# A change to a kernel

A Trainium2 kernel in raw Bass. Each change is traced through the code before it is run; then its result is given, and at the end why.

## The inputs

From the reference program:

~~~python
D_MODEL = 2048
BATCH = 1
SEQ = 256
DEPTH = 4
N_MIXERS = 3
ROPE_THETA = 10000.0
EPS = 1e-6
NEG = -1e30
DA_QK_DIM = 128
DA_V_DIM = 2 * DA_QK_DIM
DA_HEADS = D_MODEL // DA_V_DIM
DA_WIDTH = DA_HEADS * DA_V_DIM
DA_QBLOCK = 128
DA_IN = 2 * DA_HEADS * DA_QK_DIM * 2 + DA_WIDTH + DA_WIDTH
SW_HEAD_DIM = 64
SW_Q_HEADS = D_MODEL // SW_HEAD_DIM
SW_KV_HEADS = SW_Q_HEADS // 8
SW_GROUP = SW_Q_HEADS // SW_KV_HEADS
SW_WIDTH = SW_Q_HEADS * SW_HEAD_DIM
WINDOW = 128
SW_IN = SW_WIDTH + 2 * SW_KV_HEADS * SW_HEAD_DIM + SW_WIDTH
ML_HEADS = 8
ML_V_DIM = D_MODEL // ML_HEADS
ML_QK_DIM = ML_V_DIM // 2
ML_WIDTH = ML_HEADS * ML_V_DIM
ML_CHUNK = 64
ML_IN = 2 * ML_HEADS * ML_QK_DIM + ML_WIDTH + ML_WIDTH + 2 * ML_HEADS + ML_WIDTH
N_A = (DEPTH + 2) // 3
N_B = (DEPTH + 1) // 3
N_C = DEPTH // 3
kernel_name = "hybrid_diffattn_swa_sink_mlstm_gated"
_drawn_inputs = setup_inputs
def setup_inputs(seed: int = 0) -> dict:
    key = jax.random.key(seed)
    ks = jax.random.split(key, 16)
    f32 = jnp.float32
    nrm = lambda k, shape, s: jax.random.normal(k, shape, f32) * s
    x = jax.random.normal(ks[0], (BATCH, SEQ, D_MODEL), f32)
    positions = jnp.broadcast_to(jnp.arange(SEQ, dtype=jnp.int32), (BATCH, SEQ))
    norm_g = 1.0 + nrm(ks[1], (DEPTH, D_MODEL), 0.02)
    final_g = 1.0 + nrm(ks[2], (D_MODEL,), 0.02)
    da_w_in = nrm(ks[3], (N_A, D_MODEL, DA_IN), D_MODEL ** -0.5)
    da_w_out = nrm(ks[4], (N_A, DA_WIDTH, D_MODEL), DA_WIDTH ** -0.5)
    da_lambda = nrm(ks[5], (N_A, 4, DA_QK_DIM), 0.1)
    da_subln_g = 1.0 + nrm(ks[6], (N_A, DA_V_DIM), 0.02)
    sw_w_in = nrm(ks[7], (N_B, D_MODEL, SW_IN), D_MODEL ** -0.5)
    sw_w_out = nrm(ks[8], (N_B, SW_WIDTH, D_MODEL), SW_WIDTH ** -0.5)
    sw_sinks = nrm(ks[9], (N_B, SW_Q_HEADS), 0.5)
    ml_w_in = nrm(ks[10], (N_C, D_MODEL, ML_IN), D_MODEL ** -0.5)
    ib = nrm(ks[11], (N_C, ML_HEADS), 0.1)
    fb = 3.0 + nrm(ks[12], (N_C, ML_HEADS), 0.5)
    ml_b_gates = jnp.concatenate([ib, fb], axis=-1)
    ml_w_out = nrm(ks[13], (N_C, ML_WIDTH, D_MODEL), ML_WIDTH ** -0.5)
    ml_norm_g = 1.0 + nrm(ks[14], (N_C, ML_V_DIM), 0.02)
    return {"x": x, "positions": positions, "norm_g": norm_g, "final_g": final_g,
            "da_w_in": da_w_in, "da_w_out": da_w_out, "da_lambda": da_lambda, "da_subln_g": da_subln_g,
            "sw_w_in": sw_w_in, "sw_w_out": sw_w_out, "sw_sinks": sw_sinks,
            "ml_w_in": ml_w_in, "ml_b_gates": ml_b_gates, "ml_w_out": ml_w_out, "ml_norm_g": ml_norm_g}
def setup_inputs(seed=0):
    import zlib
    import numpy as np
    out = dict(_drawn_inputs(seed))
    spreads = {}
    factors = {'final_g': 2.766, 'da_subln_g': 4.482, 'sw_sinks': 5.723, 'ml_norm_g': 8.0}
    for name, (base, spread) in spreads.items():
        noise = np.random.default_rng([zlib.crc32(name.encode()), seed]).standard_normal(out[name].shape)
        drawn = base * np.exp(spread * noise) if base else spread * noise
        out[name] = __import__('jax').numpy.asarray(drawn.astype(out[name].dtype))
    for name, factor in factors.items():
        out[name] = (out[name] * factor).astype(out[name].dtype)
    return out
~~~

## The kernel

This version passes the check below. Parts that the changes do not touch are left out, as marked.

~~~python
import math
from contextlib import ExitStack
import numpy as np
import concourse.bass as bass
from concourse import mybir
P = 128
F32 = mybir.dt.float32
F32R = mybir.dt.float32r
I32 = mybir.dt.int32
ALU = mybir.AluOpType
ACT = mybir.ActivationFunctionType
AX_X = mybir.AxisListType.X
D = 2048
S = 256
T = S // P
KC = D // P
JW = 512
PAIRS = KC // 2
RING = 8
LAG = 4
ITERS = 4
# ... lines 22 to 25 left out
LAYERS = [("da", 0), ("sw", 0), ("ml", 0), ("da", 1)]
NL = len(LAYERS)
HEAD_JOBS = {"da": 0, "sw": 1, "ml": 0}
ITER_JOBS = {"da": 4, "sw": 2, "ml": 4}
ITER_EMPTIED_BY = {"da": ["act", "act", "dve", "dve"], "sw": ["act", "dve"], "ml": ["act", "dve", "act", "dve"]}
OUT_JOBS = D // JW
BLK = 3 * P
OUT_ORDER = ([(0, p) for p in range(6)] + [(1, p) for p in range(6)] + [(0, 6), (0, 7), (1, 6), (1, 7)]
             + [(n, p) for n in (2, 3) for p in range(PAIRS)])
X_SUM, X_TURN, X_TOTAL, X_END = (18, 20, 27, 35), 33, 37, (14, 16, 24, 32)
X_WRITE, X_READ = (22, 24, 31, 39), (24, 26, 33, 41)
# ... lines 37 to 55 stand in the diff
    "x_sq":      ((0, 0, 8), (0, 0, 8), (0, 0, 8), (0, 0, 8)),
    "roped":     ((0, 0, 0), (0, 4, 0), (2, 2, 0), (0, 0, 0)),
    "k_hi":      ((0, 0, 0), (0, 0, 0), (4, 0, 0), (0, 0, 0)),
    "sink_set":  ((0, 0, 0), (0, 0, 0), (0, 1, 0), (0, 0, 0)),
    "v_staged":  ((0, 0, 0), (0, 0, 0), (0, 1, 0), (0, 0, 0)),
# ... lines 61 to 67 stand in the diff
    "g_scaled":  ((0, 0, 0), (0, 0, 0), (0, 2, 0), (0, 0, 0)),
    "x_turned":  ((0, 0, 0), (0, 0, 4), (0, 0, 3), (0, 0, 4)),
# ... lines 70 to 91 left out
KINDS = ("start", "da", "sw", "ml")
# ... lines 93 to 96 left out
        at, n = {}, 0
        for l, kind in enumerate(kinds):
# ... lines 99 to 108 left out
def in_iter(l, name, i, n):
    head, per, _ = _counts(l, name)
    return i * per + (BASE[name][l] + head + n)
def in_out(l, name, n):
    head, per, _ = _counts(l, name)
    return BASE[name][l] + head + per * ITERS + n
def _jobs():
    first, loop, out, by = [], [], [], []
    for kind, _ in LAYERS:
# ... lines 118 to 124 left out
JOB0, LOOP0, OUT0, EMPTIED_BY = _jobs()
# ... lines 126 to 139 left out
    def wait(self, but=0):
        self.eng.wait_ge(self.sem, self.more + self.n - but)
    def enter(self, i, per):
        self.at, self.per = self.n, per
# ... lines 144 to 152 left out
class Place:
    def __init__(self, l, phase, i, idx):
        self.l, self.kind, self.phase, self.i, self.idx = l, LAYERS[l][0], phase, i, idx
        self.period = PAIRS * ITER_JOBS[self.kind]
        self.first = isinstance(i, int)
        self.start = l == 0 and phase == "iter" and self.first
    def due(self, when):
        if self.phase == "iter" and when == self.idx:
            return self.i
        if self.phase == "iter" and when == self.idx + self.period and not self.first:
            return self.i - 1
        if self.phase == "out" and when == self.idx + self.period:
            return ITERS - 1
        return None
    def x_due(self, places):
        if self.phase == "out":
            return (self.l, places.index(self.idx)) if self.idx in places else None
        if self.phase == "iter" and not self.first or self.l == 0:
            return None
        at = PAIRS * OUT_JOBS + self.idx + (PAIRS * HEAD_JOBS[self.kind] if self.phase == "iter" else 0)
        return (self.l - 1, places.index(at)) if at in places else None
# ... lines 174 to 176 left out
    kind = LAYERS[l][0]
# ... lines 178 to 194 left out
def build(nc, x, positions, norm_g, final_g, da_w_in, da_w_out, da_lambda, da_subln_g, sw_w_in, sw_w_out,
          sw_sinks, ml_w_in, ml_b_gates, ml_w_out, ml_norm_g, freqs, out):
    ctx = ExitStack()
    with ctx:
        def sb(name, shape, dt=F32):
            return ctx.enter_context(nc.sbuf_tensor(name, shape, dt))
        def sem(name):
            return ctx.enter_context(nc.semaphore(name))
# ... lines 203 to 209 left out
        qs, gs = (sb(n, [P, T, JW]) for n in ("qs", "gs"))
        shared = sb("shared", [P, D])
        ks = shared[:, 0:T * JW].rearrange("p (t n) -> p t n", t=T)
# ... lines 213 to 217 left out
        th = sb("th", [P, T, JW])
# ... lines 219 to 230 left out
        rows = sb("rows", [P, P])
# ... lines 232 to 257 left out
        with ExitStack() as place:
            q0, k0 = (place.enter_context(nc.sbuf_tensor(n, [P, 4, P], F32)) for n in ("q0", "k0"))
            q1_hi, q1_lo = (place.enter_context(nc.sbuf_tensor(n, [P, 4, P], F32R)) for n in ("q1_hi", "q1_lo"))
            kT_hi, kT_lo = (place.enter_context(nc.sbuf_tensor(n, [P, 4, S], F32R)) for n in ("kT_hi", "kT_lo"))
# ... lines 262 to 265 left out
        picks, m_split = sb("picks", [P, 8, P], F32R), sb("m_split", [P, S], F32R)
        fold = sb("fold", [32, 16])
        k_groups = k_all[:].rearrange("p (c a) t x n -> p a c t x n", a=2)
        def k_part(half, a, x):
# ... lines 270 to 276 stand in the diff
        sw_p_hi, sw_p_lo = ([own, other[:, 0:2 * BLK].rearrange("p (h n) -> p h n", h=2)]
                            for own, other in ((p_hi, v_hi), (p_lo, v_lo)))
        v_both = v_hi[:, 2 * BLK:2 * BLK + 2 * P].rearrange("p (t n) -> p t n", t=T)
        th_rows = th[:].rearrange("p t (c n) -> p (t c) n", c=2)
        def q_part(hi, b, a):
            at = 64 * (a if hi else 1 - a)
            return q_split[at:at + 64].rearrange("p (b c a) n -> p b a c n", b=2, a=2)[:, b, a]
        def turned(b):
            return tp[b][:].rearrange("p (c n) -> p c n", c=2)
        def q_turned(b, a):
            return tp[b][64 * a:64 * a + 64, :].rearrange("p (c n) -> p c n", c=2)
        vs_row, gs_row = scr_flat[0:8], gs[0:8].rearrange("p t n -> p (t n)")
        o_blocks = scr_flat[:, 4 * BLK:4 * BLK + T * JW].rearrange("p (t j n) -> p t j n", t=T, j=4)
        o_dram = nc.dram_tensor("o_turning", (P, T * JW), F32, kind="Internal").ap()
# ... lines 291 to 296 stand in the diff
                    gs[:].rearrange("p t (j n) -> p t j n", j=4)]
        x_landed = [th, qs]
        def x_chunk(n, c):
# ... lines 300 to 305 stand in the diff
        RUN = T * (PAD + P)
# ... lines 307 to 309 left out
        def bank(name):
            return ctx.enter_context(nc.psum_tensor(name, [P, 512], F32))
        acc = [[bank(f"acc{b}{t}") for t in range(T)] for b in range(2)]
        tp = [bank(f"tp{b}") for b in range(2)]
        sc = [bank(f"sc{b}") for b in range(2)]
# ... lines 315 to 322 left out
        full = {n: sem(n + "_full") for n in ("tp_0", "tp_1", "sc_0", "sc_1")}
        free = {n: sem(n + "_free") for n in ("tp_0", "tp_1", "sc_0", "sc_1")}
        sig = {n: sem(n) for n in COUNTS if n not in full}
# ... lines 326 to 337 left out
        def wait_emptied(eng, l, j, i=0):
            who, value = emptied(l, j, i)
            eng.wait_ge(act_emptied if who == "act" else dve_emptied, value)
# ... lines 341 to 348 left out
        def _(sp):
# ... lines 350 to 366 left out
            def load_x0(c):
                cols = slice(S * c, S * c + S)
                sp.dma_start(xres[:, :, cols], x[0, :, cols].rearrange("(t p) n -> p t n", p=P)).then_inc(x0_in[c], 16)
            load_x0(0)
            def load_small():
                def small(dst, src):
                    sp.dma_start(dst, src).then_inc(small_in, 16)
# ... lines 374 to 376 left out
                small(scr_flat[:, 0:1024],
# ... lines 378 to 408 stand in the diff
                    s = q % PAIRS
# ... lines 410 to 417 stand in the diff
            def load(w, col, J, pair_of=0, also=None):
                for p in range(PAIRS):
                    s = p
                    sp.wait_ge(pairs_done, PAIRS * J + p + 1 - PAIRS)
                    rows_of = w[P * 2 * p:P * 2 * p + 2 * P, :].rearrange("(k p) n -> p k n", p=P)
                    if pair_of:
                        half = JW // 2
                        for a, arrived in enumerate((raw_half, raw_full)):
                            sp.dma_start(raw[:, 2 * s:2 * s + 2, half * a:half * a + half],
                                         rows_of[:, :, bass.ds(col + pair_of * a, half)]).then_inc(arrived[s], 16)
                    else:
                        sp.dma_start(raw[:, 2 * s:2 * s + 2, :], rows_of[:, :, bass.ds(col, JW)])\
                          .then_inc(raw_full[s], 16)
                    if also:
                        also(p)
            for l, (kind, n) in enumerate(LAYERS):
                w_in = {"da": da_w_in, "sw": sw_w_in, "ml": ml_w_in}[kind][n]
                w_out = {"da": da_w_out, "sw": sw_w_out, "ml": ml_w_out}[kind][n]
# ... lines 436 to 464 stand in the diff
                load_out(w_out, l)
            for t in range(T):
                rows_t = slice(P * t, P * t + P)
                sp.wait_ge(y_ready, 3 * t + 1)
                sp.dma_start(out[0, rows_t, 0:JW], xres[:, t, 0:JW]).then_inc(stored, 16)
                sp.wait_ge(y_act, 2 * t + 1)
                sp.dma_start(out[0, rows_t, JW:2 * JW], xres[:, t, JW:2 * JW]).then_inc(stored, 16)
                sp.wait_ge(y_ready, 3 * t + 3)
                sp.dma_start(out[0, rows_t, 3 * JW:], qs[:, t, :]).then_inc(stored, 16)
            sp.wait_ge(stored, 16 * 4 * T)
# ... lines 475 to 531 left out
        def _(act):
# ... lines 533 to 602 left out
            def v_evac(l, J, i, b, dst, heads=None):
                act.wait_ge(pairs_done, PAIRS * (J + 1))
                act.wait_ge(rstd_ready, 2 * l + 2)
                for t in range(T):
                    src = acc[b][t][:]
                    if heads:
                        src = src.rearrange("p (h n) -> p h n", h=heads)
# ... lines 610 to 617 left out
            def take(dst, name, b_ap, index):
                act.wait_ge(full[name], index + 1)
                act.activation(dst, b_ap, ACT.Copy).then_inc(free[name], 1)
            def exps(l, i, m, slot):
                scale = (128 if LAYERS[l][0] == "da" else 64) ** -0.5
                act.wait_ge(sig["neg_max"], in_iter(l, "neg_max", i, m + 1))
                for t in range(T):
                    cols = slice(0, P) if t == 0 else slice(P, BLK)
                    act.activation(scr[:, slot, cols], scr[:, slot, cols], ACT.Exp, bias=neg_max_t[:, slot, t:t + 1],
                                   scale=scale, accum_out=exp_sum[:, slot, t:t + 1]).then_inc(sig["exp_done"], 1)
            def squares(l, i, h, scale=None):
# ... lines 629 to 635 stand in the diff
                        act.wait_ge(sig["ssq_done"], value)
                    act.activation(junk_o[:], ml_values(h, t)[:, 0:S] if ml else sc[h][:, S * t:S * t + S], ACT.Square,
                                   scale=1.0 if scale is None else scale(h, t),
                                   accum_out=o_ss[:, h, t:t + 1]).then_inc(sig["ssq_done"], 1)
            def o_turned_hi(l, i):
                act.wait_ge(sig["o_moved"], in_iter(l, "o_moved", i, 16))
                for c in range(4):
                    dst = ot_hi[:, bass.ds(4 * i + c, 1), :].rearrange("p a (j n) -> p (a j) n", n=32)
                    act.activation(dst, o_chunk(c), ACT.Copy, scale=scale_col(l, c % 2)).then_inc(sig["t_hi"], 1)
            def side_da(w, l):
                def job(i, j):
                    return LOOP0[l] + 4 * i + j
                par = LOOP0[l] % 2
# ... lines 649 to 662 stand in the diff
                for m in range(4):
                    if (i := w.due(DA["softmax"] + m)) is not None:
# ... lines 665 to 671 stand in the diff
                        squares(l, i, h)
                if (i := w.due(DA["g_tanh"])) is not None:
# ... lines 674 to 676 left out
            def side_sw(w, l):
# ... lines 678 to 680 left out
                if (i := w.due(SW["v_stage"])) is not None:
                    wait_emptied(act, l, JOB0[l])
# ... lines 683 to 728 left out
            def side_ml(w, l):
# ... lines 730 to 732 left out
                if w.phase == "iter" and w.first:
                    if w.idx in (6, 7):
                        if w.idx == 7:
                            act.wait_ge(picks_ready, 1)
                        part = slice(0, P) if w.idx == 6 else slice(32, 40)
# ... lines 738 to 745 left out
                    if w.idx == 17:
                        act.wait_ge(full["tp_1"], in_head(l, "tp_1", 3))
                        act.activation(exp_nm[:], tp[1][:, 0:16].rearrange("p (t h) -> p t h", t=T), ACT.Exp, scale=-1.0)\
                           .then_inc(free["tp_1"], 1)
                    for n in range(4):
                        if w.idx == 17 + min(n, 2):
                            name = f"sc_{n % 2}"
                            take(wide[:, 2 * n:2 * n + 2, :], name, sc[n % 2][:], in_head(l, name, n // 2))
# ... lines 754 to 763 stand in the diff
                        act.activation(scr[:, h, :], scr[:, h, :], ACT.Exp, scale=-1.0).then_inc(sig["exp_done"], 1)
                for h in range(2):
                    if (i := w.due(ML["weigh"][h])) is not None:
                        act.wait_ge(sig["p_whole"], in_iter(l, "p_whole", i, h + 1))
                        act.activation(p_hi[:, h, :], scr[:, 2 + h, :], ACT.Copy).then_inc(sig["p_hi"], 1)
# ... lines 769 to 784 left out
            def pair(w, j0, i, j, p):
                J = j0 + ITER_JOBS[w.kind] * i
# ... lines 787 to 823 left out
        def _(pe):
            def fill_wait(name, index):
                if not isinstance(index, int) or index > 0:
                    pe.wait_ge(free[name], index)
# ... lines 828 to 839 left out
            def turn_eight(src, index):
                for b in range(2):
                    turn_four(src, index[b], b)
# ... lines 843 to 863 left out
            def mixed(h, index):
                name = f"sc_{h}"
                fill_wait(name, index)
                va, vb = ((da_v_hi[:, t, S * h:S * h + S], da_v_lo[:, t, S * h:S * h + S]) for t in range(T))
# ... lines 868 to 883 stand in the diff
                        three(s[:, P:BLK], q1_hi[:, m, :], q1_lo[:, m, :], kT_hi[:, m, :], kT_lo[:, m, :], True, True)\
                            .then_inc(full[name], 1)
# ... lines 886 to 896 stand in the diff
                if w.phase == "iter" and w.first and w.idx == SW["k_T"]:
                    pe.wait_ge(sig["roped"], in_head(l, "roped", 2))
                    fill_wait("sc_1", in_head(l, "sc_1", 0))
# ... lines 900 to 903 left out
                if (i := w.due(SW["q_T"])) is not None:
                    pe.wait_ge(sig["roped"], in_iter(l, "roped", i, 2))
                    turn_eight(lambda t: qs[:, t, :], [in_iter(l, f"tp_{b}", i, 0) for b in range(2)])
                for g in range(4):
                    if (i := w.due(SW["pv"][g])) is not None:
# ... lines 909 to 913 left out
                        hi, lo = sw_p_hi[g % 2], sw_p_lo[g % 2]
# ... lines 915 to 949 left out
            def gates(w, l):
# ... lines 951 to 975 left out
                for n in range(4):
                    if w.idx == 13 + n // 2 * 2:
# ... lines 978 to 981 left out
                        fill_wait(f"sc_{b}", in_head(l, f"sc_{b}", n // 2))
                        for c in range(2):
                            m = pe.matmul(sc[b][:, S * c:S * c + S], picks[:, 2 * n + c, :], m_split[:], start=True, stop=True)
                        m.then_inc(full[f"sc_{b}"], 1)
# ... lines 986 to 1008 stand in the diff
                        first.then_inc(full[f"sc_{h}"], 1)
                        last.then_inc(full[f"tp_{h}"], 1)
            sides = {"da": side_da, "sw": side_sw, "ml": side_ml}
            def inputs_ready(w, j, p):
                if w.start and j == 0:
                    pe.wait_ge(free[f"tp_{p % 2}"], in_out(-1, f"tp_{p % 2}", p // 2 + 1))
                    return
                for b in {0: (0, 1), 6: (0,), 7: (1,)}.get(p, ()):
                    name = f"tp_{b}"
                    if w.phase == "out" and j == 0 and w.kind == "sw":
                        pe.wait_ge(sig["ot_done"], in_iter(w.l, "ot_done", ITERS - 2 if p == 0 else ITERS - 1,
# ... lines 1020 to 1028 left out
            def pair(w, j0, i, j, p):
                J = j0 + ITER_JOBS[w.kind] * i
# ... lines 1031 to 1093 left out
        def _(dve):
# ... lines 1095 to 1177 left out
            def x_turned_lo(l, n):
                if l == NL - 1:
                    return
                if not x_on_pe(l, n):
                    dve.wait_ge(sig[f"x_moved_{n % 2}"], in_out(l, f"x_moved_{n % 2}", 16 * (n // 2 + 1)))
                    for c in range(4):
                        at = KC * (l + 1) + 4 * n + c
                        lo, hi = (buf[:, 4 * n + c, :].rearrange("p (j n) -> p j n", n=32)
# ... lines 1186 to 1189 left out
                    op.then_inc(sig["x_lo"], 1)
# ... lines 1191 to 1193 left out
            def x_half_turned_lo(l, n, b):
                at = KC * (l + 1) + 4 * n + 2 * b
                turned_lo(lambda c: xt_lo[:, 4 * n + c, :], lambda c: xt_hi[:, 4 * n + c, :].bitcast(F32), b, f"tp_{b}",
                          x_tp(l, n)[b], [gcol[:, at + c2:at + c2 + 1] for c2 in range(2)],
                          in_out(l, "t_hi", 4 * n + 2 * b))
            def o_turn(l, i, uses):
# ... lines 1200 to 1211 stand in the diff
                    lo, hi = (buf[:, bass.ds(4 * i + c, 1), :].rearrange("p a (j n) -> p (a j) n", n=32)
# ... lines 1213 to 1218 left out
            def sum_squares(l):
                dve.wait_ge(sig["x_sq"], in_out(l, "x_sq", 8))
# ... lines 1221 to 1294 left out
            def v_rest(l, i, b, hi, lo, heads=None):
                for t in range(T):
                    dve.wait_ge(sig["v_hi"], in_iter(l, "v_hi", i, t + 1))
                    src = acc[b][t][:]
                    if heads:
                        src = src.rearrange("p (h n) -> p h n", h=heads)
                    dve.scalar_tensor_tensor(lo[:, t], src, rstd[:, t:t + 1], hi[:, t].bitcast(F32), ALU.mult, ALU.subtract)\
                       .then_inc(dve_emptied, 1)
            def side_da(w, l):
                n_da = LAYERS[l][1]
                par = LOOP0[l] % 2
                for t in range(T):
                    if (i := w.due(DA["q_evac"] + t)) is not None:
                        wait_emptied(dve, l, LOOP0[l], i)
                        rope(qs, t, 4, 64, cos_a, sin_a, JW, in_iter(l, "roped", i, t))
# ... lines 1310 to 1325 stand in the diff
                for h in range(2):
                    if (i := w.due(DA["diff"][h])) is not None:
# ... lines 1328 to 1331 left out
                        blocks = (slice(0, P), slice(P, BLK))
# ... lines 1333 to 1340 left out
                if (i := w.due(DA["v_evac"])) is not None:
# ... lines 1342 to 1348 stand in the diff
                if (i := w.due(DA["gate"])) is not None:
                    gate(l, LOOP0[l] + 4 * i + 3, i, 1 - par)
# ... lines 1351 to 1460 left out
            def gates(w, l):
# ... lines 1462 to 1467 left out
                    dve.tensor_copy(gate_rows, tp[0][0:32, 0:S]).then_inc(free["tp_0"], 1)
# ... lines 1469 to 1490 left out
                    dve.tensor_copy(F_t[:].rearrange("p a b -> p (a b)"), tp[1][:, 0:24]).then_inc(free["tp_1"], 1)
# ... lines 1492 to 1499 left out
                    dve.tensor_copy(F_r[:], r[:, 1]).then_inc(free["tp_0"], 1)
                    dve.wait_ge(free["tp_0"], in_head(l, "tp_0", 2))
                    own.wait()
                for n in range(7):
                    if w.idx == 14 + n // 4:
                        step = 2 ** n
                        src, dst = (run_a, run_b) if n % 2 == 0 else (run_b, run_a)
# ... lines 1507 to 1512 left out
                if w.idx == 15:
                    src, dst = run_b, run_a
# ... lines 1515 to 1518 left out
                    hi, lo = (m_split[at:at + 8].rearrange("p (t n) -> p t n", t=T) for at in (0, 32))
                    dve.tensor_tensor(m_r[:], top, F_r[:], ALU.add).then_inc(gate_dve, 1)
                    chain(dve.tensor_copy(hi, top))
                    dve.tensor_tensor(lo, top, hi.bitcast(F32), ALU.subtract).then_inc(gate_dve, 1)
            to_view = scr_flat[:, 4 * BLK:4 * BLK + T * JW].rearrange("p (t n) -> p t n", t=T)
            def side_ml(w, l):
# ... lines 1525 to 1538 stand in the diff
                            dve.wait_ge(free[f"sc_{h}"], in_head(l, f"sc_{h}", 1))
                            dve.wait_ge(gate_dve, 4)
# ... lines 1541 to 1543 left out
                        head = 2 * i + h
# ... lines 1545 to 1565 left out
                if (i := w.due(ML["v_evac"])) is not None:
                    v_rest(l, i, 1 - par, ml_v_hi[:, :, :, 0:S], ml_v_lo[:, :, :, 0:S], heads=2)
# ... lines 1568 to 1574 stand in the diff
                    chain(dve.scalar_tensor_tensor(den_i[:], den_s[:], -1.0, den_s[:], ALU.mult, ALU.max))
# ... lines 1576 to 1582 left out
                if (i := w.due(ML["gate"])) is not None:
                    wait_emptied(dve, l, LOOP0[l] + 2, i)
# ... lines 1585 to 1689 left out
~~~

## The check

Each version is built for the chip and then run in the instruction-level simulator with its race detector on. The run must end, and the outputs must be finite and agree with the reference within bounds. A version can fail by a data race, a semaphore race, a deadlock, NaN or inf, wrong values, a read of memory that it has not written, or a refusal by the build. The simulator fills memory that was never written with NaN and refuses most reads of bytes that still belong to an earlier tile. The race detector takes semaphore waits and drains, with what follows from them, as order. Queue order serves between TensorE's matmuls and transposes, except in the row-tile case below; on another engine it does not order a compute instruction's write after an earlier compute instruction's read, whatever the distance. It also counts as data races, when nothing orders them, two engines on one PSUM bank and 32-partition quadrant, reads included; two matmuls from different row tiles of one tiling mode into one bank and quadrant; and two Pool instructions in which different Q7 cores both read or both write the same 16 partitions, the cores being counted from each operand's start partition. A wait on an engine's compute instruction covers its earlier compute instructions. Most reads of SBUF or PSUM bytes last written under another tensor's name are refused, padding included.

## Change 1, to the kernel above

~~~diff
--- before.py
+++ after.py
@@ -37,19 +37,19 @@
 X_SPLIT, X_SPLIT_PE = (24, 26, 33, 40), 37
 X_GAIN = (20, 22, 29)
 MOVED = {"da": 4, "sw": 3, "ml": 4}
-DA = dict(q_evac=11, q_T=10, q_copy=14, k_evac=19, k_T=18, k_copy=22, v_evac=27,
+DA = dict(q_evac=11, q_turn=12, q_write=19, q_read=21, q_copy=20, k_evac=19, k_T=18, k_copy=22, v_evac=27,
           score=20, softmax=24, diff=(26, 28), p_T=(24, 26), p_copy=(28, 30), pv=(27, 29), ssq=(31, 33),
-          g_tanh=35, gate=36, mix=37, o_write=42, o_read=44, o_split=43)
+          g_tanh=35, gate=36, mix=37, o_write=43, o_read=45, o_split=45)
 SW = dict(kv_evac=3, sink_set=10, v_stage=14, k_T=5, k_hi=9, k_lo=(10, 13), q_evac=11, q_T=11, q_hi=(15, 16), q_lo=(15, 15, 17, 18),
           score=12, softmax=16, p_T=14, p_copy=18, pv=(17, 19, 21, 23), o_sum=(22, 24, 26, 28),
           sink=(20, 24), den=(22, 25), g_tanh=19, gate=20, g_scale=(23, 26), g_T=(22, 24),
           o_gate=(26, 28), o_hi=(27, 29), o_lo=(29, 30))
-ML = dict(qk_evac=11, qk_T=15, qk_copy=19, score=(17, 18), decay=(18, 19), weigh=(21, 22),
+ML = dict(qk_evac=11, q_turn=12, q_write=17, q_read=19, qk_copy=19, score=(17, 18), decay=(18, 19), weigh=(21, 22),
           v_evac=19, pv=(20, 21), den=25, ssq=26, comb=29, o_tanh=27,
-          g_tanh=35, gate=36, mix=37, o_write=42, o_read=44, o_split=43)
+          g_tanh=35, gate=36, mix=37, o_write=43, o_read=45, o_split=45)
 COUNTS = {
-    "tp_0":      ((0, 0, 4), (0, 3, 0), (0, 6, 1), (2, 2, 0)),
-    "tp_1":      ((0, 0, 4), (0, 3, 0), (0, 6, 1), (3, 2, 0)),
+    "tp_0":      ((0, 0, 4), (0, 2, 0), (0, 6, 1), (2, 1, 0)),
+    "tp_1":      ((0, 0, 4), (0, 2, 0), (0, 6, 1), (3, 1, 0)),
     "sc_0":      ((0, 0, 0), (0, 3, 0), (0, 8, 0), (2, 2, 0)),
     "sc_1":      ((2, 0, 0), (0, 3, 0), (1, 4, 0), (2, 2, 0)),
     "t_hi":      ((0, 0, 16), (0, 4, 16), (0, 2, 16), (0, 4, 16)),
@@ -61,7 +61,11 @@
     "split_hi":  ((0, 0, 0), (0, 0, 0), (0, 4, 0), (0, 0, 0)),
     "split_lo":  ((0, 0, 0), (0, 0, 0), (0, 2, 0), (0, 0, 0)),
     "neg_max":   ((0, 0, 0), (0, 4, 0), (0, 8, 0), (0, 0, 0)),
-    "qk_hi":     ((0, 0, 0), (0, 4, 0), (0, 0, 0), (0, 2, 0)),
+    "qk_hi":     ((0, 0, 0), (0, 3, 0), (0, 0, 0), (0, 2, 0)),
+    "q_turned":  ((0, 0, 0), (0, 1, 0), (0, 0, 0), (0, 1, 0)),
+    "q_written": ((0, 0, 0), (0, 64, 0), (0, 0, 0), (0, 64, 0)),
+    "q_moved":   ((0, 0, 0), (0, 16, 0), (0, 0, 0), (0, 16, 0)),
+    "q_lo":      ((0, 0, 0), (0, 1, 0), (0, 0, 0), (0, 2, 0)),
     "v_hi":      ((0, 0, 0), (0, 2, 0), (0, 1, 0), (0, 2, 0)),
     "p_hi":      ((0, 0, 0), (0, 2, 0), (0, 8, 0), (0, 2, 0)),
     "o_rest":    ((0, 0, 0), (0, 0, 0), (0, 4, 0), (0, 0, 0)),
@@ -270,7 +274,6 @@
             return k_groups[64 * half:64 * half + 64, a, :, :, x, :]
         def k_turned(a):
             return sc[1][64 * a:64 * a + 64, :].rearrange("p (c t n) -> p c t n", c=2, t=T)
-        ml_q1, ml_k1 = q0, k0
         ml_q_hi, ml_q_lo, ml_k0_hi, ml_k0_lo = kT_hi, kT_lo, q1_hi, q1_lo
         da_v_hi, da_v_lo = (a[:, 0:T * JW].rearrange("p (t n) -> p t n", t=T) for a in (v_hi, v_lo))
         ml_v_hi, ml_v_lo = (a[:].rearrange("p (t h n) -> p t h n", t=T, h=2) for a in (v_hi, v_lo))
@@ -291,6 +294,16 @@
         o_rows = o_dram.rearrange("(j n) (t i r) -> n t j i r", j=4, t=T, i=4)
         def o_chunk(c):
             return th[:].rearrange("p t (j k n) -> p (t j) k n", j=4, k=4)[:, :, c, :]
+        q_dram = nc.dram_tensor("q_turning", (P, T * JW), F32, kind="Internal").ap()
+        q_rows = q_dram.rearrange("(j n) (t i r) -> n t j i r", j=4, t=T, i=4)
+        q_landed = qs[:].rearrange("p t (i k r) -> p (t i) k r", i=4, k=4)
+        ml_k1 = k0
+        def q_chunks(c, t=None, n=None):
+            blocks = slice(0, 8) if t is None else slice(4 * t, 4 * t + 4)
+            part = q_landed[:, blocks]
+            return part[:, :, c, :] if n is None else part[:, :, c:c + n, :].rearrange("p a k r -> p k a r")
+        def in_blocks(part):
+            return part.rearrange("p k (a r) -> p k a r", r=32)
         x_dram = [nc.dram_tensor(f"x_turning{b}", (P, T * JW), F32, kind="Internal").ap() for b in range(2)]
         x_rows = [d.rearrange("(j n) (t i r) -> n t j i r", j=4, t=T, i=4) for d in x_dram]
         x_blocks = [scr_flat[:, 4 * BLK:4 * BLK + T * JW].rearrange("p (t j n) -> p t j n", t=T, j=4),
@@ -300,6 +313,8 @@
             return x_landed[n % 2][:].rearrange("p t (j k n) -> p (t j) k n", j=4, k=4)[:, :, c, :]
         def x_on_pe(l, n):
             return l < 0 or l < NL - 1 and n >= MOVED[LAYERS[l][0]]
+        def x_kept(l, n):
+            return l == NL - 1 or x_on_pe(l, n)
         def x_tp(l, n):
             use = n if l < 0 else n - MOVED[LAYERS[l][0]]
             return [in_out(l, f"tp_{b}", use) for b in range(2)]
@@ -378,31 +393,42 @@
                       da_lambda.rearrange("l a n -> (l a n)").rearrange("(a n) -> a n", a=1).to_broadcast([P, 1024]))
                 small(sinks[:], sw_sinks.to_broadcast([P, 32]))
                 small(gbias[:], ml_b_gates.to_broadcast([P, 16]))
-            def move_o(l, i, idx):
-                at = idx + PAIRS * ITER_JOBS[LAYERS[l][0]]
-                if LAYERS[l][0] == "sw":
-                    return
-                if at == DA["o_write"]:
-                    sp.wait_ge(sig["o_turned"], in_iter(l, "o_turned", i, 1))
-                    for b in range(4):
-                        sp.dma_start(o_rows[:, :, :, b, :], o_blocks[32 * b:32 * b + 32]).then_inc(sig["o_written"], 16)
-                if at == DA["o_read"]:
-                    sp.wait_ge(sig["o_written"], in_iter(l, "o_written", i, 64))
-                    sp.dma_start(th[:].rearrange("p t n -> p (t n)"), o_dram).then_inc(sig["o_moved"], 16)
-            def move_x(l, at):
-                for n in range(MOVED[LAYERS[l][0]] if 0 <= l < NL - 1 else 0):
+            def write(rows, blocks, turned, value, written):
+                sp.wait_ge(sig[turned], value)
+                for i in range(4):
+                    sp.dma_start(rows[:, :, :, i, :], blocks[32 * i:32 * i + 32]).then_inc(sig[written], 16)
+            def read(landing, rows, written, value, moved):
+                sp.wait_ge(sig[written], value)
+                sp.dma_start(landing[:].rearrange("p t n -> p (t n)"), rows).then_inc(sig[moved], 16)
+            def move_q(w, l):
+                when = DA if w.kind == "da" else ML
+                if (i := w.due(when["q_write"])) is not None:
+                    write(q_rows, o_blocks, "q_turned", in_iter(l, "q_turned", i, 1), "q_written")
+                if (i := w.due(when["q_read"])) is not None:
+                    read(qs, q_dram, "q_written", in_iter(l, "q_written", i, 64), "q_moved")
+            def move_o(w, l):
+                when = DA if w.kind == "da" else ML
+                if (i := w.due(when["o_write"])) is not None:
+                    write(o_rows, o_blocks, "o_turned", in_iter(l, "o_turned", i, 1), "o_written")
+                if (i := w.due(when["o_read"])) is not None:
+                    read(th, o_dram, "o_written", in_iter(l, "o_written", i, 64), "o_moved")
+            def move_x(w):
+                if (ln := w.x_due(X_WRITE)) is not None and not x_kept(*ln):
+                    l, n = ln
+                    b = n % 2
+                    write(x_rows[b], x_blocks[b], "x_turned", in_out(l, "x_turned", n + 1), f"x_written_{b}")
+                if (ln := w.x_due(X_READ)) is not None and not x_kept(*ln):
+                    l, n = ln
                     b, use = n % 2, n // 2
-                    if at == X_WRITE[n]:
-                        sp.wait_ge(sig["x_turned"], in_out(l, "x_turned", n + 1))
-                        for i in range(4):
-                            sp.dma_start(x_rows[b][:, :, :, i, :], x_blocks[b][32 * i:32 * i + 32])\
-                              .then_inc(sig[f"x_written_{b}"], 16)
-                    if at == X_READ[n]:
-                        sp.wait_ge(sig[f"x_written_{b}"], in_out(l, f"x_written_{b}", 64 * (use + 1)))
-                        if use:
-                            sp.wait_ge(sig["x_lo"], in_out(l, "x_lo", n - 1))
-                        sp.dma_start(x_landed[b][:].rearrange("p t n -> p (t n)"), x_dram[b])\
-                          .then_inc(sig[f"x_moved_{b}"], 16)
+                    if use:
+                        sp.wait_ge(sig["x_lo"], in_out(l, "x_lo", n - 1))
+                    read(x_landed[b], x_dram[b], f"x_written_{b}", in_out(l, f"x_written_{b}", 64 * (use + 1)),
+                         f"x_moved_{b}")
+            def moves(w):
+                if w.kind != "sw":
+                    move_o(w, w.l)
+                    move_q(w, w.l)
+                move_x(w)
             def load_out(w, l):
                 for q in range(len(OUT_ORDER)):
                     n, p = OUT_ORDER[q]
@@ -410,8 +436,7 @@
                     sp.wait_ge(pairs_done, PAIRS * (OUT0[l] - 1) + q + 1)
                     rows_of = w[P * 2 * p:P * 2 * p + 2 * P, :].rearrange("(k p) n -> p k n", p=P)
                     sp.dma_start(raw[:, 2 * s:2 * s + 2, :], rows_of[:, :, JW * n:JW * n + JW]).then_inc(raw_full[s], 16)
-                    move_o(l, ITERS - 1, q)
-                    move_x(l, q)
+                    moves(Place(l, "out", None, q))
                     if l == NL - 1 and q == 2 * PAIRS:
                         sp.dma_start(shared[:],
                                      final_g.rearrange("(a n) -> a n", a=1).to_broadcast([P, D])).then_inc(final_in, 16)
@@ -436,29 +461,23 @@
                 def iteration(i):
                     J = LOOP0[l] + ITER_JOBS[kind] * i
                     opening = l == 0 and isinstance(i, int)
-                    ahead = PAIRS * (OUT_JOBS + HEAD_JOBS[kind])
-                    def moves(p):
-                        if isinstance(i, int):
-                            move_x(l - 1, ahead + PAIRS + p)
-                        else:
-                            move_o(l, i - 1, PAIRS + p)
-                    moves_0 = (lambda p: move_x(l - 1, ahead + p)) if isinstance(i, int) else None
+                    also = [lambda p, j=j: moves(Place(l, "iter", i, PAIRS * j + p)) for j in range(ITER_JOBS[kind])]
                     if kind == "da":
                         for j in range(4):
                             if opening and j == 0:
                                 load_first(w_in)
                             else:
-                                load(w_in, D * j + JW * i, J + j, also={0: moves_0, 1: moves}.get(j))
+                                load(w_in, D * j + JW * i, J + j, also=also[j])
                     elif kind == "sw":
-                        load(w_in, JW * i, J, also=moves_0)
-                        load(w_in, D + JW + JW * i, J + 1)
+                        load(w_in, JW * i, J, also=also[0])
+                        load(w_in, D + JW + JW * i, J + 1, also=also[1])
                     else:
-                        load(w_in, JW // 2 * i, J, pair_of=D // 2, also=moves_0)
-                        load(w_in, D + JW * i, J + 1, also=moves)
-                        load(w_in, 2 * D + JW * i, J + 2)
-                        load(w_in, 3 * D + 16 + JW * i, J + 3)
+                        load(w_in, JW // 2 * i, J, pair_of=D // 2, also=also[0])
+                        load(w_in, D + JW * i, J + 1, also=also[1])
+                        load(w_in, 2 * D + JW * i, J + 2, also=also[2])
+                        load(w_in, 3 * D + 16 + JW * i, J + 3, also=also[3])
                 if kind == "sw":
-                    load(w_in, D, JOB0[l], also=lambda p: move_x(l - 1, PAIRS * OUT_JOBS + p))
+                    load(w_in, D, JOB0[l], also=lambda p: moves(Place(l, "head", None, p)))
                 iteration(0)
                 with sp.Fori(1, ITERS) as i:
                     iteration(i)
@@ -629,7 +648,7 @@
                 ml = LAYERS[l][0] == "ml"
                 act.wait_ge(full[f"sc_{h}"], in_iter(l, f"sc_{h}", i, 2 if ml else 3))
                 if ml:
-                    act.wait_ge(full[f"tp_{h}"], in_iter(l, f"tp_{h}", i, 2))
+                    act.wait_ge(full[f"tp_{h}"], in_iter(l, f"tp_{h}", i, 1))
                 for t in range(T):
                     value = in_iter(l, "ssq_done", i, 2 * h + t)
                     if not (l == 0 and isinstance(i, int) and i == 0 and h + t == 0):
@@ -649,14 +668,13 @@
                 if (i := w.due(DA["q_evac"])) is not None:
                     evac(l, job(i, 0), i, par, qs)
                 if (i := w.due(DA["q_copy"])) is not None:
-                    for b in range(2):
-                        act.wait_ge(full[f"tp_{b}"], in_iter(l, f"tp_{b}", i, 1))
-                        act.activation(q1_hi[:, 2 * b:2 * b + 2, :], turned(b)[:, :, P:S], ACT.Copy).then_inc(sig["qk_hi"], 1)
+                    act.wait_ge(sig["q_moved"], in_iter(l, "q_moved", i, 16))
+                    act.activation(in_blocks(q1_hi[:]), q_chunks(0, 1, 4), ACT.Copy).then_inc(sig["qk_hi"], 1)
                 if (i := w.due(DA["k_evac"])) is not None:
                     evac(l, job(i, 1), i, 1 - par, ks)
                 if (i := w.due(DA["k_copy"])) is not None:
                     for b in range(2):
-                        act.wait_ge(full[f"tp_{b}"], in_iter(l, f"tp_{b}", i, 2))
+                        act.wait_ge(full[f"tp_{b}"], in_iter(l, f"tp_{b}", i, 1))
                         act.activation(kT_hi[:, 2 * b:2 * b + 2, :], turned(b), ACT.Copy).then_inc(sig["qk_hi"], 1)
                 if (i := w.due(DA["v_evac"])) is not None:
                     v_evac(l, job(i, 2), i, par, da_v_hi)
@@ -665,7 +683,7 @@
                         exps(l, i, m, m)
                 for h in range(2):
                     if (i := w.due(DA["p_copy"][h])) is not None:
-                        act.wait_ge(full[f"tp_{h}"], in_iter(l, f"tp_{h}", i, 3))
+                        act.wait_ge(full[f"tp_{h}"], in_iter(l, f"tp_{h}", i, 2))
                         act.activation(p_hi[:, h, :], tp[h][:, 0:BLK], ACT.Copy).then_inc(sig["p_hi"], 1)
                 for h in range(2):
                     if (i := w.due(DA["ssq"][h])) is not None:
@@ -754,10 +772,9 @@
                 if (i := w.due(ML["qk_evac"])) is not None:
                     evac(l, job(i, 0), i, par, qs)
                 if (i := w.due(ML["qk_copy"])) is not None:
-                    act.wait_ge(full["tp_0"], in_iter(l, "tp_0", i, 1))
-                    act.activation(ml_q_hi[:, 0:2, :], turned(0), ACT.Copy).then_inc(sig["qk_hi"], 1)
-                    act.wait_ge(full["tp_1"], in_iter(l, "tp_1", i, 1))
-                    act.activation(ml_k0_hi[:, 0:2, :], turned(1)[:, :, 0:P], ACT.Copy).then_inc(sig["qk_hi"], 1)
+                    act.wait_ge(sig["q_moved"], in_iter(l, "q_moved", i, 16))
+                    act.activation(in_blocks(ml_q_hi[:, 0:2, :]), q_chunks(0, None, 2), ACT.Copy).then_inc(sig["qk_hi"], 1)
+                    act.activation(in_blocks(ml_k0_hi[:, 0:2, :]), q_chunks(2, 0, 2), ACT.Copy).then_inc(sig["qk_hi"], 1)
                 for h in range(2):
                     if (i := w.due(ML["decay"][h])) is not None:
                         act.wait_ge(sig["decay_arg"], in_iter(l, "decay_arg", i, h + 1))
@@ -868,16 +885,14 @@
                 _, last = weighted(sc[h][:, 0:S], sc[h][:, S:2 * S], h, va, vb)
                 last.then_inc(full[name], 1)
             def side_da(w, l):
-                if (i := w.due(DA["q_T"])) is not None:
-                    pe.wait_ge(sig["roped"], in_iter(l, "roped", i, 2))
-                    turn_eight(lambda t: qs[:, t, :], [in_iter(l, f"tp_{b}", i, 0) for b in range(2)])
                 if (i := w.due(DA["k_T"])) is not None:
                     pe.wait_ge(sig["roped"], in_iter(l, "roped", i, 4))
-                    turn_eight(lambda t: ks[:, t, :], [in_iter(l, f"tp_{b}", i, 1) for b in range(2)])
+                    turn_eight(lambda t: ks[:, t, :], [in_iter(l, f"tp_{b}", i, 0) for b in range(2)])
                 for m in range(4):
                     if (i := w.due(DA["score"] + m)) is not None:
+                        pe.wait_ge(sig["q_lo"], in_iter(l, "q_lo", i, 1))
                         for b in range(2):
-                            pe.wait_ge(free[f"tp_{b}"], in_iter(l, f"tp_{b}", i, 2))
+                            pe.wait_ge(free[f"tp_{b}"], in_iter(l, f"tp_{b}", i, 1))
                         name, s = f"sc_{m % 2}", sc[m % 2]
                         fill_wait(name, in_iter(l, name, i, m // 2))
                         pe.matmul(s[:, 0:P], q0[:, m, :], k0[:, m, :], start=True, stop=True)
@@ -886,11 +901,11 @@
                 for h in range(2):
                     if (i := w.due(DA["p_T"][h])) is not None:
                         pe.wait_ge(sig["diff_done"], in_iter(l, "diff_done", i, 2 * h + 2))
-                        fill_wait(f"tp_{h}", in_iter(l, f"tp_{h}", i, 2))
+                        fill_wait(f"tp_{h}", in_iter(l, f"tp_{h}", i, 1))
                         for c in range(3):
                             turn(tp[h][:, P * c:P * c + P], scr[:, 2 * h, P * c:P * c + P], f"tp_{h}" if c == 2 else None)
                     if (i := w.due(DA["pv"][h])) is not None:
-                        pe.wait_ge(free[f"tp_{h}"], in_iter(l, f"tp_{h}", i, 3))
+                        pe.wait_ge(free[f"tp_{h}"], in_iter(l, f"tp_{h}", i, 2))
                         wait_emptied(pe, l, LOOP0[l] + 2, i)
                         mixed(h, in_iter(l, f"sc_{h}", i, 2))
             def side_sw(w, l):
@@ -986,23 +1001,19 @@
             def side_ml(w, l):
                 if w.phase == "iter" and w.first:
                     gates(w, l)
-                if (i := w.due(ML["qk_T"])) is not None:
-                    wait_emptied(pe, l, LOOP0[l], i)
-                    turn_eight(lambda t: qs[:, t, :], [in_iter(l, f"tp_{b}", i, 0) for b in range(2)])
                 for h in range(2):
                     if (i := w.due(ML["score"][h])) is not None:
-                        for b in range(2):
-                            pe.wait_ge(free[f"tp_{b}"], in_iter(l, f"tp_{b}", i, 1))
+                        pe.wait_ge(sig["q_lo"], in_iter(l, "q_lo", i, 2))
                         fill_wait(f"sc_{h}", in_iter(l, f"sc_{h}", i, 0))
                         three(sc[h][:, 0:S], ml_k0_hi[:, h, :], ml_k0_lo[:, h, :], ml_q_hi[:, h, :], ml_q_lo[:, h, :], True, True)
-                        pe.matmul(sc[h][:, S:BLK], ml_k1[:, h, :], ml_q1[:, h, :], start=True, stop=True)\
+                        pe.matmul(sc[h][:, S:BLK], ml_k1[:, h, :], q_chunks(h, 1), start=True, stop=True)\
                           .then_inc(full[f"sc_{h}"], 1)
                     if (i := w.due(ML["pv"][h])) is not None:
                         wait_emptied(pe, l, LOOP0[l] + 1, i)
                         pe.wait_ge(free[f"sc_{h}"], in_iter(l, f"sc_{h}", i, 1))
                         pe.wait_ge(gate_dve, 7)
                         fill_wait(f"sc_{h}", in_iter(l, f"sc_{h}", i, 1))
-                        fill_wait(f"tp_{h}", in_iter(l, f"tp_{h}", i, 1))
+                        fill_wait(f"tp_{h}", in_iter(l, f"tp_{h}", i, 0))
                         pe.wait_ge(sig["p_lo"], in_iter(l, "p_lo", i, h + 1))
                         va, vb = ((ml_v_hi[:, t, h, :], ml_v_lo[:, t, h, :]) for t in range(T))
                         first, last = weighted(ml_values(h, 0), ml_values(h, 1), h, va, vb)
@@ -1200,12 +1211,17 @@
                 for h in range(2):
                     dve.wait_ge(free[f"sc_{h}"], in_iter(l, f"sc_{h}", i, uses))
                     if LAYERS[l][0] == "ml":
-                        dve.wait_ge(free[f"tp_{h}"], in_iter(l, f"tp_{h}", i, 2))
+                        dve.wait_ge(free[f"tp_{h}"], in_iter(l, f"tp_{h}", i, 1))
                 if not (isinstance(i, int) and i == 0):
                     dve.wait_ge(sig["o_moved"], in_iter(l, "o_moved", i, 0))
                 op = dve.transpose(o_blocks.rearrange("p t j (k n) -> p t k j n", n=32),
                                    gs[:].rearrange("p t (k j n) -> p t k j n", k=4, j=4))
                 op.then_inc(sig["o_turned"], 1)
+            def q_turn(l, i):
+                if not (isinstance(i, int) and i == 0):
+                    dve.wait_ge(sig["o_written"], in_iter(l, "o_written", i, 0))
+                dve.transpose(o_blocks.rearrange("p t j (k n) -> p t k j n", n=32),
+                              qs[:].rearrange("p t (k j n) -> p t k j n", k=4, j=4)).then_inc(sig["q_turned"], 1)
             def o_turned_lo(l, i):
                 dve.wait_ge(sig["o_moved"], in_iter(l, "o_moved", i, 16))
                 for c in range(4):
@@ -1310,16 +1326,23 @@
                     if (i := w.due(DA["k_evac"] + t)) is not None:
                         wait_emptied(dve, l, LOOP0[l] + 1, i)
                         rope(ks, t, 4, 64, cos_a, sin_a, JW, in_iter(l, "roped", i, 2 + t))
-                for n, (at, whole, hi, lo, cols) in enumerate((("q_copy", q0, q1_hi, q1_lo, slice(P, S)),
-                                                               ("k_copy", k0, kT_hi, kT_lo, slice(0, S)))):
-                    if (i := w.due(DA[at])) is not None:
-                        for b in range(2):
-                            two = slice(2 * b, 2 * b + 2)
-                            dve.wait_ge(full[f"tp_{b}"], in_iter(l, f"tp_{b}", i, n + 1))
-                            dve.wait_ge(sig["qk_hi"], in_iter(l, "qk_hi", i, 2 * n + b + 1))
-                            dve.tensor_copy(whole[:, two, :], turned(b)[:, :, 0:P])
-                            dve.tensor_tensor(lo[:, two, :], turned(b)[:, :, cols], hi[:, two, :].bitcast(F32), ALU.subtract)\
-                               .then_inc(free[f"tp_{b}"], 1)
+                if (i := w.due(DA["q_turn"])) is not None:
+                    dve.wait_ge(sig["roped"], in_iter(l, "roped", i, 2))
+                    q_turn(l, i)
+                if (i := w.due(DA["q_copy"])) is not None:
+                    dve.wait_ge(sig["q_moved"], in_iter(l, "q_moved", i, 16))
+                    dve.tensor_copy(in_blocks(q0[:]), q_chunks(0, 0, 4))
+                    dve.wait_ge(sig["qk_hi"], in_iter(l, "qk_hi", i, 1))
+                    dve.tensor_tensor(in_blocks(q1_lo[:]), q_chunks(0, 1, 4), in_blocks(q1_hi[:].bitcast(F32)), ALU.subtract)\
+                       .then_inc(sig["q_lo"], 1)
+                if (i := w.due(DA["k_copy"])) is not None:
+                    for b in range(2):
+                        two = slice(2 * b, 2 * b + 2)
+                        dve.wait_ge(full[f"tp_{b}"], in_iter(l, f"tp_{b}", i, 1))
+                        dve.wait_ge(sig["qk_hi"], in_iter(l, "qk_hi", i, b + 2))
+                        dve.tensor_copy(k0[:, two, :], turned(b)[:, :, 0:P])
+                        dve.tensor_tensor(kT_lo[:, two, :], turned(b), kT_hi[:, two, :].bitcast(F32), ALU.subtract)\
+                           .then_inc(free[f"tp_{b}"], 1)
                 for m in range(4):
                     if (i := w.due(DA["softmax"] + m)) is not None:
                         row_maxima(l, i, m, m, m % 2, in_iter(l, f"sc_{m % 2}", i, m // 2), mask_da)
@@ -1342,7 +1365,7 @@
                     v_rest(l, i, par, da_v_hi, da_v_lo)
                 for h in range(2):
                     if (i := w.due(DA["p_copy"][h])) is not None:
-                        dve.wait_ge(full[f"tp_{h}"], in_iter(l, f"tp_{h}", i, 3))
+                        dve.wait_ge(full[f"tp_{h}"], in_iter(l, f"tp_{h}", i, 2))
                         dve.wait_ge(sig["p_hi"], in_iter(l, "p_hi", i, h + 1))
                         dve.tensor_tensor(p_lo[:, h, :], tp[h][:, 0:BLK], p_hi[:, h, :].bitcast(F32), ALU.subtract)\
                            .then_inc(free[f"tp_{h}"], 1)
@@ -1525,14 +1548,17 @@
                 par = LOOP0[l] % 2
                 if w.phase == "iter" and w.first:
                     gates(w, l)
+                if (i := w.due(ML["q_turn"])) is not None:
+                    wait_emptied(dve, l, LOOP0[l], i)
+                    q_turn(l, i)
                 if (i := w.due(ML["qk_copy"])) is not None:
-                    for b, (whole, hi, lo, cols) in enumerate(((ml_q1, ml_q_hi, ml_q_lo, slice(0, S)),
-                                                               (ml_k1, ml_k0_hi, ml_k0_lo, slice(0, P)))):
-                        dve.wait_ge(full[f"tp_{b}"], in_iter(l, f"tp_{b}", i, 1))
+                    dve.wait_ge(sig["q_moved"], in_iter(l, "q_moved", i, 16))
+                    dve.tensor_copy(in_blocks(ml_k1[:, 0:2, :]), q_chunks(2, 1, 2))
+                    for b, (hi, lo, src) in enumerate(((ml_q_hi, ml_q_lo, q_chunks(0, None, 2)),
+                                                       (ml_k0_hi, ml_k0_lo, q_chunks(2, 0, 2)))):
                         dve.wait_ge(sig["qk_hi"], in_iter(l, "qk_hi", i, b + 1))
-                        dve.tensor_copy(whole[:, 0:2, :], turned(b)[:, :, P:S])
-                        dve.tensor_tensor(lo[:, 0:2, :], turned(b)[:, :, cols], hi[:, 0:2, :].bitcast(F32), ALU.subtract)\
-                           .then_inc(free[f"tp_{b}"], 1)
+                        dve.tensor_tensor(in_blocks(lo[:, 0:2, :]), src, in_blocks(hi[:, 0:2, :].bitcast(F32)), ALU.subtract)\
+                           .then_inc(sig["q_lo"], 1)
                 for h in range(2):
                     if (i := w.due(ML["decay"][h])) is not None:
                         if w.first:
@@ -1568,7 +1594,7 @@
                 if (i := w.due(ML["den"])) is not None:
                     for h in range(2):
                         dve.wait_ge(full[f"sc_{h}"], in_iter(l, f"sc_{h}", i, 2))
-                        dve.wait_ge(full[f"tp_{h}"], in_iter(l, f"tp_{h}", i, 2))
+                        dve.wait_ge(full[f"tp_{h}"], in_iter(l, f"tp_{h}", i, 1))
                         for t in range(T):
                             own.step(dve.tensor_copy(den_s[:, h, t:t + 1], ml_values(h, t)[:, S:S + 1]))
                     own.wait()
~~~

### Trace

1. The hunks in order.
 - Schedules: `q_T`/`qk_T` go; `q_turn`, `q_write`, `q_read` arrive; `o_write`, `o_read`, `o_split` move to 43, 45, 45.
 - `COUNTS`: tp_0/tp_1 lose one use per da and ml iteration, `qk_hi` for da is 3, and four q semaphores are new.
 - Views: `q_dram`, `q_rows`, `q_landed`, `q_chunks`, `in_blocks`, `x_kept`.
 - SP: `write`, `read`, `move_q`, and moves driven by `Place`.
 - ACT: q copies read `qs`; tp waits drop by one.
 - PE: q transposes are removed, `q_lo` waits added, and ml reads `q_chunks(h, 1)` from `qs`.
 - DVE: `q_turn` writes `o_blocks`; q copies read `qs`.

2. Layout. `q_turn` uses the same views as `o_turn`: source `(k j n)`, result `(k n)` per j. `q_rows` has the form of `o_rows`, and the read is flat. Chunk c is therefore found in `qs` as blocks (t, i), k=c, 32 columns, as `o_chunk` finds it in `th`. `q_chunks(0, 1, 4)` is [P,4,4,32] over blocks 4..7, and `in_blocks(q1_hi[:])` is [P,4,4,32]. `q_chunks(0, None, 2)` is [P,2,8,32] against `ml_q_hi[:, 0:2, :]`, 256 columns as 8 by 32. In ml, `qs` holds q in chunks 0,1 and k in 2,3; k block 0 goes to `ml_k0_hi` and block 1 to `ml_k1`. `in_blocks` merges to three free dimensions at most. The values agree.

3. Counts. da tp: k is use 0 (full 1), p is use 1 (full 2), per iteration 2. `pv` waits free 2, and the score waits free 1. ml: only `pv` fills tp, index 0, and readers wait 1. `qk_hi` in da: q is 1, k is 2 and 3, matching `b + 2`. `q_lo`: da 1, ml 2. `q_written` 64 is four DMAs of 16; `q_moved` is 16. These agree with `COUNTS`.

4. Can the new chain block? SP at place n has loaded pair n, which needs `pairs_done` of n-7. The constants imply that ACT/DVE places run four ahead of PE (q evac at 11 after pair 7; old `qk_T` 15, copy 19). In da, DVE stops at 20 for `q_moved`. SP place 21 needs PE pairs 0..13, all split before DVE place 20. SP place 19 waits `q_turned` from DVE place 12. DVE place 12 waits old `o_written`, issued at SP place 11 (43-32), which waits `o_turned` of DVE place 5. In ml, the read at 19 needs pairs 0..11 and DVE stops at 19; PE score 17 comes after that copy in time. No cycle appears.

5. Out phase: o write at 11, read at 13, split at 13. PE's `(0, 6)` stands at output position 12, which is DVE time 16. SP place 13 needs only pairs 0..5 of the output. It closes.

6. Does `q_turn` overwrite `o_blocks` while the o DMA reads it? For i>0 it waits `in_iter(l, "o_written", i, 0)`, that is 64·i above base: trip 1 waits 64, trip 3 waits 192. The next 64 come only after the next `o_turned`, so no other increment can meet the wait. In trip 0 of a later layer the last users are x turnings; their split waits `x_moved_0`, which SP issues after `x_written_0`, and the last of them stands before place 12.

7. Does `o_turn` overwrite it while the q DMA reads? DVE waits `q_moved` at the copy, and SP issued that read after `q_written` reached 64. ACT's writes to the same bytes as ml `o_tanh` come at 27, after ACT's own `q_moved` wait at 19. The Trainium skill's DMA page says that only the full increment means all data landed; both waits are full.

8. `qs` hazards. The DMA write into `qs` follows `q_turned`, then `q_written`, so the transpose's read is over. Next trip's ACT evac writes `qs` after `pairs_done` for job 0; PE passed `wait_ge(sig["q_lo"], ...)` before, DVE's reads precede that increment, and ACT's reads reach it through `qk_hi`. PE's own ml read of `qs` precedes those pairs as well. DVE's rope write after its old reads is ordered through the same ACT evac. The landing of x in `qs` in the out phase follows `x_turned` and `pairs_done`.

9. Destination buffers. `q1_hi`, `q0`, `kT_hi` and `k0` were protected by the tp full waits now removed. ACT passed `pairs_done` of job 0 of this trip, issued after the previous trip's scores. DVE gets `q_moved`, which descends from that evac. At a layer change DVE's former accesses precede `q_turned`, which ACT sees through `q_moved`. `q0` is no longer written in ml, and nothing printed reads it there.

10. In da the score reads `q0`, `q1_hi` and `q1_lo` behind `q_lo` 1, and `k0`, `kT` behind the tp free counts. In ml `ml_k1` is copied before both `q_lo` increments. `q_chunks(h, 1)` is fp32 in SBUF with 4·32 = 128 moving columns, legal for one bank; `k0` is fp32 too.

11. SP rewiring. X_WRITE 39 gives place 7 of the next da/ml trip 0, or of the sw head; `x_due` adds 32 to the place, and 8 more after a head job. sw moves three chunks, and `x_kept` drops n=3 there and everything in layer 3. Layer 0 returns None in iterations. `load_first` skips the hook, but places 0..7 of layer 0 trip 0 hold no move. Swapping the two waits for use 1 is harmless: `x_lo` 2 comes from chunks 0 and 1.

12. Could the ml gate scans of trip 0 lie in `scr_flat[0:8]` columns 1536..2559 while `q_turn` writes at place 12? The placement of `run_a`, `run_b` and the gate rows is left out, so this stays undecided and gives no fault. `rope`'s scratch is left out too.

13. Weighing. Layout, counts, slots and hazards close. The riskiest access is `q_turn` into `o_blocks` between the two DMAs; it is closed before by the `o_written` wait and after by `q_moved`. The forecast is a pass, with the unseen gate buffers as remaining doubt.

Verdict before the run: it passes the check (chance of passing: 77 in 100).

### Result

The version failed with a data race.

~~~text
RaceCondition: Single-core race (core 0)
WRITE(k0) without proper synchronization with prior op READ(picks) which is PE instruction #3976, but this WRITE is only synchronized with PE instructions through #3963.
Prior Instruction I-7643 :  PE Matmult wait:S[sc_0_free]>=45 out=[dt.float32@sc0_set:[[512, 128], [1, 256]]] in=[dt.float32r@m_split_set:[[256, 128], [1, 256]], dt.float32r@picks_set+512:[[1024, 128], [1, 128]]] start_tensor_calc=True stop_tensor_calc=True tile_size=(128, 128) tile_position=(0, 0) 
Current Instruction I-12244 : DVE TensorCopy wait:S[q_moved]>=80 out=[dt.float32@k0_set:[[512, 128], [1, 256]]] in=[dt.float32@qs_set+576:[[1024, 128], [32, 2], [128, 4], [1, 32]]] 
~~~

## Trying a fix

The current instruction is DVE's `tensor_copy` into `ml_k1`, alias `k0`. The prior one is PE's gate matmul: offset 512 is row 4 of `picks`, so n=2, c=0. `picks` likely reuses the bytes of `q0` and `k0` after `place` closes, which puts `k0[:, 0:2]` on rows 4 and 5. The 80 in `q_moved` is da's 4·16 plus 16, hence ml trip 0. Before the change `full["tp_0"]` and `full["tp_1"]` came from `qk_T` at 15, behind PE's gate matmuls. `q_turn` waits only for the evacuation, so `q_moved` does not prove PE #3976, and the copy is ordered with PE only through #3963. A repair that keeps the copy in `k0` must order it after n=2's matmuls. ACT's `take` calls wait for them and stand before its `qk_hi` increments, so waiting for `qk_hi` 1 supplies this. ACT's own writes follow the takes, and both `lo` writes follow `qk_hi`. The da copy into `q0` has no gate matmuls near it.

~~~diff
--- before.py
+++ after.py
@@ -1554,4 +1554,5 @@
                 if (i := w.due(ML["qk_copy"])) is not None:
                     dve.wait_ge(sig["q_moved"], in_iter(l, "q_moved", i, 16))
+                    dve.wait_ge(sig["qk_hi"], in_iter(l, "qk_hi", i, 1))
                     dve.tensor_copy(in_blocks(ml_k1[:, 0:2, :]), q_chunks(2, 1, 2))
                     for b, (hi, lo, src) in enumerate(((ml_q_hi, ml_q_lo, q_chunks(0, None, 2)),
~~~

The first `qk_hi` increment follows ACT's four takes, and so all PE reads of `picks` and `m_split`. DVE already waited for this value a line later, so no count changes and no new cycle appears; the copy still precedes both `q_lo` increments. The run had reached ml trip 0, but later ml trips, the out phase and the last da layer are untested. A second fault hidden there is the main risk. Chance of passing: 79 in 100.

The patched version passed the check.

The check found no race, deadlock or wrong value in the patched version, which was not run on a chip. The patch cures the fault: the copy into `ml_k1` now follows ACT's takes. It gives up the overlap of that copy with ACT's `ml_q_hi` copy in every ml trip, though `gates` runs in trip 0 alone. That `picks` and `k0` share bytes is shown by the message, which sets a write of `k0` against a read of `picks`. That `picks` also lies over `q0`, and the exact offsets, rest partly on left-out lines. No other printed place needs mending.

## Why change 1 failed

The rule that decides the case is in the message: a write must be ordered after every earlier read of its bytes, and `q_moved` left this one ordered with PE only up to an instruction before the read. Before the change, `wait_ge(full[f"tp_{b}"], ...)` preceded the copy; PE filled those banks in `turn_eight`, after `gates` at place 15. The Trainium skill's overview calls unsynchronized concurrent access a real hazard, so a chip could multiply by overwritten `picks` (not run).

The trace in hindsight. Step 9 fell short. Its sentence "`q1_hi`, `q0`, `kT_hi` and `k0` were protected by the tp full waits now removed" is true, but it then checked only the previous trip's and previous layer's users of those names, assuming no other tensor shared their bytes. The closed `place` stack, followed by `picks` of shape `[P, 8, P]`, pointed to an alias. The PE loop `if w.idx == 13 + n // 2 * 2` gave the places 13 and 15 at which `picks` is read.

Step 4 already had the decisive number: the read at 19 needs only pairs 0..11, which says nothing about PE's place 15. It used this against a deadlock and did not ask what order was lost.

Step 9's remark that nothing printed reads `q0` in ml goes by the name alone, since `picks` likely covers those bytes too; it does no harm, because ml no longer writes `q0`. Step 10 looked only at the reader after the `ml_k1` copy, where the patched version adds a wait before it. Step 12 looked for gate buffers in `scr_flat` alone. Step 13's claim that hazards close was false, and the access that failed was the copy into `ml_k1`, not `q_turn` into `o_blocks`, which it called the riskiest.

To carry over. When a change removes a cross-engine wait before a write, list every earlier reader and writer of those bytes under every tensor allocated over them, not only under the written name. Then check that the waits left in the new version order the write after each of them, one-time setup reads in the first trip included.
